# A change to a kernel

A Trainium2 kernel in Tile. Each change is traced through the code before it is run; then its result is given, and at the end why.

## The inputs

From the reference program:

~~~python
D_MODEL = 1024
BATCH = 1
SEQ = 1024
DEPTH = 1
N_MIXERS = 2
D_FF = 4 * D_MODEL
EPS = 1e-6
GLA_HEADS = 4
GLA_DK = D_MODEL // 2
GLA_DV = D_MODEL
GLA_HEAD_K = GLA_DK // GLA_HEADS
GLA_HEAD_V = GLA_DV // GLA_HEADS
GLA_GATE_RANK = 16
GLA_GATE_NORM = 16.0
GLA_CHUNK = 64
GLA_IN = 2 * GLA_DK + 2 * GLA_DV + GLA_GATE_RANK
FOX_HEADS = 16
FOX_HEAD_DIM = D_MODEL // FOX_HEADS
FOX_BLOCK = 128
FOX_IN = 3 * D_MODEL + FOX_HEADS + D_MODEL
kernel_name = "gla_fox_interleaved_hybrid"
_drawn_inputs = setup_inputs
def setup_inputs(seed: int = 0) -> dict:
    key = jax.random.key(seed)
    ks = jax.random.split(key, 24)
    f32 = jnp.float32
    nrm = lambda k, shape, fan_in: jax.random.normal(k, shape, f32) * (fan_in ** -0.5)
    gain = lambda k, n: 1.0 + 0.05 * jax.random.normal(k, (n,), f32)
    return {
        "x": jax.random.normal(ks[0], (BATCH, SEQ, D_MODEL), f32),
        "l0_norm_mix": gain(ks[1], D_MODEL),
        "l0_w_in": nrm(ks[2], (D_MODEL, GLA_IN), D_MODEL),
        "l0_w_gk_up": nrm(ks[3], (GLA_GATE_RANK, GLA_DK), GLA_GATE_RANK),
        "l0_b_gk": 0.1 * jax.random.normal(ks[4], (GLA_DK,), f32),
        "l0_g_onorm": gain(ks[5], GLA_HEAD_V),
        "l0_w_out": nrm(ks[6], (GLA_DV, D_MODEL), GLA_DV),
        "l0_norm_ffn": gain(ks[7], D_MODEL),
        "l0_w_ff1": nrm(ks[8], (D_MODEL, D_FF), D_MODEL),
        "l0_w_ff2": nrm(ks[9], (D_FF, D_MODEL), D_FF),
        "l1_norm_mix": gain(ks[10], D_MODEL),
        "l1_w_in": nrm(ks[11], (D_MODEL, FOX_IN), D_MODEL),
        "l1_b_f": jax.random.uniform(ks[12], (FOX_HEADS,), f32, 1.0, 5.0),
        "l1_g_q": gain(ks[13], FOX_HEAD_DIM),
        "l1_g_k": gain(ks[14], FOX_HEAD_DIM),
        "l1_w_out": nrm(ks[15], (D_MODEL, D_MODEL), D_MODEL),
        "l1_norm_ffn": gain(ks[16], D_MODEL),
        "l1_w_ff1": nrm(ks[17], (D_MODEL, D_FF), D_MODEL),
        "l1_w_ff2": nrm(ks[18], (D_FF, D_MODEL), D_FF),
        "final_norm": gain(ks[19], D_MODEL),
    }
def setup_inputs(seed=0):
    import zlib
    import numpy as np
    out = dict(_drawn_inputs(seed))
    spreads = {}
    factors = {}
    for name, (base, spread) in spreads.items():
        noise = np.random.default_rng([zlib.crc32(name.encode()), seed]).standard_normal(out[name].shape)
        drawn = base * np.exp(spread * noise) if base else spread * noise
        out[name] = __import__('jax').numpy.asarray(drawn.astype(out[name].dtype))
    for name, factor in factors.items():
        out[name] = (out[name] * factor).astype(out[name].dtype)
    return out
~~~

## The kernel

This version passes the check below.

~~~python
from contextlib import ExitStack
import concourse.bass as bass
import concourse.tile as tile
from concourse import mybir
from concourse._compat import with_exitstack
from concourse.masks import make_identity
F32 = mybir.dt.float32
F32R = mybir.dt.float32r
BF16 = mybir.dt.bfloat16
U16 = mybir.dt.uint16
I32 = mybir.dt.int32
AF = mybir.ActivationFunctionType
ALU = mybir.AluOpType
P = 128
T = 1024
D = 1024
KT = D // P
TT = T // P
H = 4
DV = 256
FF = 4096
NF = FF // P
EPS = 1e-6
GN = 1.0 / 16.0
QS = 128.0 ** -0.5
MID = 63
LEVELS = (64, 32, 16, 8, 4, 2, 1)
RANGE = 960.0
def order_after(tc, inst, other):
    tc.add_manual_dep(
        inst.ins, other.ins.name,
        mybir.DependencyInfo(mybir.DependencyClass.Sync, mybir.DependencyReason.DATA),
        reason="memory of the earlier phase",
    )
def pairs(a, b, span=None):
    n, m = span or len(a), len(b)
    i = j = 0
    while i < len(a) or j < m:
        if j * n <= i * m and j < m or i == len(a):
            b[j]()
            j += 1
        else:
            a[i]()
            i += 1
@with_exitstack
def hybrid_trunk(ctx: ExitStack, tc: tile.TileContext, x, xT, w_head, w_r, w_gk, w_up,
                 w_out, w_ff1, w_ff2, vecs, g_fin, out):
    nc = tc.nc
    act, dve, pe, pool = nc.scalar, nc.vector, nc.tensor, nc.gpsimd
    sb = ctx.enter_context(tc.tile_pool(name="sb", bufs=1))
    ps = ctx.enter_context(tc.tile_pool(name="ps", bufs=1, space=bass.MemoryType.PSUM))
    act.preload_act_table_set("natural_log_exp_and_others")
    BUFS = dict(big=4, raw=2, w8=3, v8=2, qk=5, og=8, L=2, t4=3, at=1, t2=2, c4=2,
                S=1, Shl=1, on=2, wup=1, st=8, mm=5, gl=3)
    SHAPE = dict(big=[P, 8, 512], raw=[P, 1024], w8=[P, 2, 1024], v8=[P, 2, 1024], qk=[P, 1024],
                 og=[P, 1024], L=[P, 2, 512], t4=[P, 2, 512], at=[P, 512], t2=[P, 512],
                 c4=[P, 1024], S=[P, DV], Shl=[P, 2, DV], on=[P, DV], wup=[P, 512], st=[P, 8],
                 mm=[P, 512], gl=[P, 512])
    count = [0]
    def new(tag, dtype=F32):
        count[0] += 1
        pool_ = ps if tag in ("mm", "gl") else sb
        return pool_.tile(SHAPE[tag], dtype, tag=tag, bufs=BUFS[tag], name=f"{tag}{count[0]}")
    def f32(ap):
        return ap.bitcast(F32)
    def flat(ap):
        return ap.rearrange("p a b -> p (a b)")
    def mm(o, w, m, start, stop):
        pe.matmul(o, w, m, start=start, stop=stop)
    def mm3(o, whi, wlo, mhi, mlo, start, stop):
        mm(o, whi, mhi, start, False)
        mm(o, whi, mlo, False, False)
        mm(o, wlo, mhi, False, stop)
    def split(hi, lo, src):
        act.activation(hi, src, AF.Copy)
        dve.tensor_tensor(lo, src, f32(hi), op=ALU.subtract)
    vec = sb.tile([P, 30], F32, name="vec")
    nc.scalar.dma_start(vec[:, 0:22], vecs)
    g_mix, b_gk, g_on, g_ffn = vec[:, 0:8], vec[:, 8:12], vec[:, 12:14], vec[:, 14:22]
    one, eps, nb_gk = vec[:, 22:23], vec[:, 23:24], vec[:, 24:28]
    pool.memset(one, 1.0)
    pool.memset(eps, EPS)
    pool.tensor_scalar(nb_gk, b_gk, -1.0, None, op0=ALU.mult)
    ident = sb.tile([P, P], F32, name="ident")
    make_identity(nc, ident)
    ones = sb.tile([P, P], F32, name="ones")
    pool.memset(ones, 1.0)
    cmask = sb.tile([P, 1, P], F32, name="cmask")
    pool.memset(cmask, 1.0)
    pool.affine_select(cmask[:, 0, :], cmask[:, 0, :], [[1, P]], ALU.is_ge, 0.0, base=0, channel_multiplier=-1)
    top = sb.tile([P, 8 * H], F32, name="top")
    def rstd_of(y, ss, n, cnt):
        st = new("st")
        a, t = st[:, 0:n], new("st")[:, 0:n]
        act.activation(y, ss, AF.Ln, scale=1.0 / cnt, bias=eps)
        act.activation(y, y, AF.Exp, scale=-0.5)
        dve.tensor_scalar(a, ss, 1.0 / cnt, EPS, op0=ALU.mult, op1=ALU.add)
        dve.tensor_tensor(t, y, y, op=ALU.mult)
        dve.scalar_tensor_tensor(t, t, -0.5, a, op0=ALU.mult, op1=ALU.mult)
        dve.scalar_tensor_tensor(y, t, 1.5, y, op0=ALU.add, op1=ALU.mult)
    def bc(ap, shape):
        return ap.to_broadcast(shape)
    def unit(src, tag="w8", cuts=1):
        raw = new("raw")
        hl = new(tag, F32R)
        with tc.high_priority():
            n = 1024 // cuts
            for c in range(cuts):
                cs = slice(c * n, (c + 1) * n)
                nc.sync.dma_start(raw[:, cs], src[:, cs])
                split(hl[:, 0, cs], hl[:, 1, cs], raw[:, cs])
        return hl
    def run(general):
        stat = {n: sb.tile([P, w], F32, tag=n, bufs=1, name=f"{n}{int(general)}")
                for n, w in dict(ss1=8, rstd1=8, ss2=8, rstd2=8, ss3=16, rstd3=8).items()}
        ss1, rstd1, ss2, rstd2, ss3, rstd3 = (stat[n] for n in ("ss1", "rstd1", "ss2", "rstd2", "ss3", "rstd3"))
        xs = [[new("big", F32R) for hl in range(2)] for hf in range(2)]
        def X(hf, hl, kt):
            return xs[hf][hl][:, kt, :]
        def xtok(t, hl, kt):
            return xs[t // 4][hl][:, kt, (t % 4) * P:(t % 4) * P + P]
        def load_x(kt):
            raw = new("og")
            g = g_mix[:, kt:kt + 1]
            for hf in range(2):
                r = raw[:, hf * 512:(hf + 1) * 512]
                if kt == 0:
                    nc.scalar.dma_start(r, xT[kt * P:(kt + 1) * P, hf * 512:(hf + 1) * 512])
                elif hf == 0:
                    nc.scalar.dma_start(raw, xT[kt * P:(kt + 1) * P, :])
                dve.tensor_scalar(X(hf, 0, kt), r, g, None, op0=ALU.mult)
                dve.scalar_tensor_tensor(X(hf, 1, kt), r, g, f32(X(hf, 0, kt)), op0=ALU.mult, op1=ALU.subtract)
        pq = [new("mm") for _ in range(2)]
        pk = [new("mm") for _ in range(2)]
        pv = [new("mm")] + [new("gl") for _ in range(3)]
        u = None
        for kt in range(KT):
            if kt % 2 == 0:
                u = unit(w_head[0, kt // 2], cuts=2 if kt == 0 else 1)
            load_x(kt)
            w = [u[:, hl, (kt % 2) * 512:(kt % 2) * 512 + 512] for hl in range(2)]
            st, sp = kt == 0, kt == KT - 1
            for hf in range(2):
                for o, c0 in ((pq, 0), (pk, P)):
                    mm3(o[hf], w[0][:, c0:c0 + P], w[1][:, c0:c0 + P], X(hf, 0, kt), X(hf, 1, kt), st, sp)
                for t in range(4 * hf, 4 * hf + 4):
                    o = pv[t // 2][:, (t % 2) * DV:(t % 2) * DV + DV]
                    mm3(o, xtok(t, 0, kt), xtok(t, 1, kt), w[0][:, 256:512], w[1][:, 256:512],
                        st and t % 2 == 0, sp and t % 2 == 1)
        for t in range(TT):
            xr = new("og")
            nc.sync.dma_start(xr, x[t * P:(t + 1) * P, :])
            act.activation(xr, xr, AF.Square, accum_out=ss1[:, t:t + 1])
        rstd_of(rstd1, ss1, 8, D)
        rbc = new("c4")
        for hf in range(2):
            dg = new("t2")
            pb = new("mm")
            for c in range(4):
                cs = slice(c * P, c * P + P)
                dve.tensor_scalar(dg[:, cs], ident, rstd1[:, hf * 4 + c:hf * 4 + c + 1], None, op0=ALU.mult)
                mm(pb[:, cs], ones, dg[:, cs], True, True)
            act.activation(rbc[:, hf * 512:(hf + 1) * 512], pb, AF.Copy)
        def half(hf):
            return slice(hf * 512, hf * 512 + 512)
        def evac_q(dst, hf, p_, scale):
            if scale is None:
                dve.tensor_tensor(dst[:, half(hf)], p_, rbc[:, half(hf)], op=ALU.mult)
            else:
                dve.scalar_tensor_tensor(dst[:, half(hf)], p_, scale, rbc[:, half(hf)], op0=ALU.mult, op1=ALU.mult)
        def evac_v(v8, t, p_):
            c = t % 4
            dst = [v8[:, hl, c * DV:(c + 1) * DV] for hl in range(2)]
            act.activation(dst[0], p_, AF.Copy, scale=rstd1[:, t:t + 1])
            dve.scalar_tensor_tensor(dst[1], p_, rstd1[:, t:t + 1], f32(dst[0]), op0=ALU.mult, op1=ALU.subtract)
        q, k, A, v, og = {}, {}, {}, {}, {}
        q[0], k[0] = new("qk"), new("qk")
        for hf in range(2):
            evac_q(q[0], hf, pq[hf], QS)
            evac_q(k[0], hf, pk[hf], None)
        for hf in range(2):
            v[0, hf] = new("v8", F32R)
            for t in range(4 * hf, 4 * hf + 4):
                evac_v(v[0, hf], t, pv[t // 2][:, (t % 2) * DV:(t % 2) * DV + DV])
        wgr = new("og")
        nc.sync.dma_start(wgr[:, 0:128], w_gk)
        wgs = new("og", F32R)
        wgr3 = wgr[:, 0:128].rearrange("p (k r) -> p k r", r=16)
        wgs5 = wgs.rearrange("p (k g b r) -> p k g b r", k=8, g=4, b=2)
        for g in range(4):
            split(wgs5[:, :, g, 0, :], wgs5[:, :, g, 1, :], wgr3)
        wur = new("og")
        for g in range(8):
            nc.sync.dma_start(wur[g * 16:(g + 1) * 16, 0:512], w_up)
        wus = new("wup", F32R)
        act.activation(wus, wur[:, 0:512], AF.Copy)
        for r0 in (32, 96):
            rs = slice(r0, r0 + 32)
            dve.tensor_tensor(wus[rs, :], wur[rs, 0:512], f32(wus[rs, :]), op=ALU.subtract)
        gk = new("c4", F32R)
        for hf in range(2):
            pg = new("mm")
            for kt in range(KT):
                for hl in range(2):
                    mm(pg, wgs[:, kt * P:(kt + 1) * P], X(hf, hl, kt), kt == 0 and hl == 0, kt == KT - 1 and hl == 1)
            tg = new("t2")
            dve.tensor_tensor(tg, pg, rbc[:, half(hf)], op=ALU.mult)
            act.activation(gk[:, half(hf)], tg, AF.Copy)
            dve.tensor_tensor(gk[64:128, half(hf)], tg[64:128, :], f32(gk[64:128, half(hf)]), op=ALU.subtract)
        ops = {}
        state = {}
        def gate(h, hf):
            if hf == 0:
                A[h] = new("qk")
            zp = new("gl")
            mm(zp, wus[:, h * P:(h + 1) * P], gk[:, half(hf)], True, True)
            l, r = new("t2"), new("t2")
            act.activation(l, zp, AF.Abs, bias=b_gk[:, h:h + 1])
            act.activation(l, l, AF.Exp, scale=-1.0)
            act.activation(l, l, AF.Ln, bias=one)
            act.activation(r, zp, AF.Relu, scale=-1.0, bias=nb_gk[:, h:h + 1])
            dve.tensor_tensor(r, r, l, op=ALU.add)
            ah = A[h][:, half(hf)]
            for c in range(4):
                cs = slice(c * P, c * P + P)
                dve.tensor_tensor_scan(ah[:, cs], ones, r[:, cs], 0.0, op0=ALU.mult, op1=ALU.add)
        def chunks(ap):
            return ap.rearrange("p (c t) -> p c t", t=P)
        def prep_fast(h, hf):
            a = chunks(A[h][:, half(hf)])
            L = new("L")
            lq, lk = L[:, 0, :], L[:, 1, :]
            dve.tensor_tensor(chunks(lq), a, bc(a[:, :, MID:MID + 1], [P, 4, P]), op=ALU.subtract)
            act.activation(lk, lq, AF.Exp, scale=GN)
            act.activation(lq, lq, AF.Exp, scale=-GN)
            e = state[h, hf] = new("st")
            e3 = e.rearrange("p (b c) -> p b c", b=2)
            act.activation(e3[:, 0, :].unsqueeze(2), a[:, :, MID:MID + 1], AF.Exp, scale=-GN)
            pool.tensor_copy(e3[:, 1, :].unsqueeze(2), chunks(lq)[:, :, P - 1:P])
            pool.tensor_copy(top[:, 8 * h + 4 * hf:8 * h + 4 * hf + 4].unsqueeze(2), a[:, :, P - 1:P])
            dve.tensor_tensor(lq, lq, q[h][:, half(hf)], op=ALU.mult)
            dve.tensor_tensor(lk, lk, k[h][:, half(hf)], op=ALU.mult)
            dp = new("gl")
            for c in range(4):
                cs = slice(c * P, c * P + P)
                mm(dp[:, cs], lk[:, cs], lq[:, cs], True, True)
            at = new("at")
            dve.tensor_tensor(chunks(at), chunks(dp), bc(cmask, [P, 4, P]), op=ALU.mult)
            finish_prep(h, hf, at, lq, lk)
        def finish_prep(h, hf, at, lq, lk):
            ah, qb, kd = (new("t4", F32R) for _ in range(3))
            split(ah[:, 0, :], ah[:, 1, :], at)
            split(qb[:, 0, :], qb[:, 1, :], lq)
            kp = new("gl")
            for c in range(4):
                cs = slice(c * P, c * P + P)
                pe.transpose(kp[:, cs], lk[:, cs], ident)
            split(kd[:, 0, :], kd[:, 1, :], kp)
            ops[h, hf] = ah, qb, kd
        def prep_general(h, hf):
            a = A[h][:, half(hf)]
            qh, kh = q[h][:, half(hf)], k[h][:, half(hf)]
            at = new("at")
            pool.memset(at, 0.0)
            dp = new("gl")
            for c in range(4):
                cs = slice(c * P, c * P + P)
                mm(dp[:, cs], kh[:, cs], qh[:, cs], True, True)
            dve.copy_predicated(chunks(at), bc(ident.bitcast(I32).unsqueeze(1), [P, 4, P]), chunks(dp))
            for s in LEVELS:
                nb = 64 // s
                L = new("L")
                lq, lk = L[:, 0, :], L[:, 1, :]
                a3 = a.rearrange("p (n t) -> p n t", t=2 * s)
                d3 = lq.rearrange("p (n t) -> p n t", t=2 * s)
                q3 = qh.rearrange("p (n t) -> p n t", t=2 * s)
                dve.tensor_tensor(d3, a3, bc(a3[:, :, s - 1:s], [P, 4 * nb, 2 * s]), op=ALU.subtract)
                act.activation(d3[:, :, s:], d3[:, :, s:], AF.Exp, scale=-GN)
                act.activation(d3[:, :, :s], d3[:, :, :s], AF.Exp, scale=GN)
                dve.tensor_tensor(lk, lq, kh, op=ALU.mult)
                dve.tensor_tensor(d3[:, :, s:], d3[:, :, s:], q3[:, :, s:], op=ALU.mult)
                lp = new("gl")
                for c in range(4):
                    mm(lp[:, c * 64:(c + 1) * 64], lk[:, c * P:(c + 1) * P], d3[:, c * nb:(c + 1) * nb, s:], True, True)
                a4 = at.rearrange("p (c n t) -> p c n t", c=4, t=2 * s)[:, :, :, s:]
                m4 = bc(level_mask[s].bitcast(U16).rearrange("p o (n t) -> p o n t", t=s), [P, 4, nb, s])
                dve.copy_predicated(a4, m4, lp[:, 0:256].rearrange("p (c n t) -> p c n t", c=4, t=s))
            L = new("L")
            lq, lk = L[:, 0, :], L[:, 1, :]
            act.activation(lq, a, AF.Exp, scale=-GN)
            e = state[h, hf] = new("st")
            e3 = e.rearrange("p (b c) -> p b c", b=2)
            pool.memset(e3[:, 0, :], 1.0)
            pool.tensor_copy(e3[:, 1, :].unsqueeze(2), chunks(lq)[:, :, P - 1:P])
            dve.tensor_tensor(lq, lq, qh, op=ALU.mult)
            dve.tensor_tensor(chunks(lk), chunks(a), bc(chunks(a)[:, :, P - 1:P], [P, 4, P]), op=ALU.subtract)
            act.activation(lk, lk, AF.Exp, scale=GN)
            dve.tensor_tensor(lk, lk, kh, op=ALU.mult)
            finish_prep(h, hf, at, lq, lk)
        def chunk(h, c):
            hf, cc = c // 4, c % 4
            (ah, qb, kd), v8 = ops[h, hf], v[h, hf]
            ks = slice(cc * P, cc * P + P)
            vs = slice(cc * DV, cc * DV + DV)
            o_, s_ = new("gl"), None
            o = o_[:, 0:DV]
            if c > 0:
                S = state[h, "S"]
                mm3(o, qb[:, 0, ks], qb[:, 1, ks], S[:, 0, :], S[:, 1, :], True, False)
            mm3(o, ah[:, 0, ks], ah[:, 1, ks], v8[:, 0, vs], v8[:, 1, vs], c == 0, True)
            if c < TT - 1:
                s_ = o_[:, DV:2 * DV]
                mm3(s_, kd[:, 0, ks], kd[:, 1, ks], v8[:, 0, vs], v8[:, 1, vs], True, True)
                e = state[h, hf].rearrange("p (b c) -> p b c", b=2)
                if general:
                    g_here, g_next = e[:, 1, cc:cc + 1], None
                else:
                    en = state[h, (c + 1) // 4].rearrange("p (b c) -> p b c", b=2)
                    g_here, g_next = state.get((h, "g")), new("st")[:, 0:1]
                    pool.tensor_tensor(g_next, e[:, 1, cc:cc + 1], en[:, 0, (c + 1) % 4:(c + 1) % 4 + 1], op=ALU.mult)
                    state[h, "g"] = g_next
                if c == 0:
                    state[h, "Z"] = new("S")
                    dve.tensor_copy(state[h, "Z"], s_)
                else:
                    dve.scalar_tensor_tensor(state[h, "Z"], state[h, "Z"], g_here, s_, op0=ALU.mult, op1=ALU.add)
                S = state[h, "S"] = new("Shl", F32R)
                Z = state[h, "Z"]
                if general:
                    split(S[:, 0, :], S[:, 1, :], Z)
                else:
                    act.activation(S[:, 0, :], Z, AF.Copy, scale=g_next)
                    dve.scalar_tensor_tensor(S[:, 1, :], Z, g_next, f32(S[:, 0, :]), op0=ALU.mult, op1=ALU.subtract)
            if c == 0:
                og[2 * h], og[2 * h + 1] = new("og"), new("og")
            ss = new("st")
            on = new("on")
            act.activation(on, o, AF.Square, accum_out=ss[:, 0:1])
            rstd_of(ss[:, 1:2], ss[:, 0:1], 1, DV)
            act.activation(on, o, AF.Copy, scale=ss[:, 1:2])
            tp = new("gl")
            for j in range(2):
                pe.transpose(tp[:, j * P:(j + 1) * P], on[:, j * P:(j + 1) * P], ident)
            for j in range(2):
                act.activation(og[2 * h + j][:, c * P:(c + 1) * P], tp[:, j * P:(j + 1) * P], AF.Copy,
                               scale=g_on[:, j:j + 1])
        prep = prep_general if general else prep_fast
        def gla_steps(h):
            res = [lambda hf=hf: gate(h, hf) for hf in range(2)]
            if not general:
                res += [lambda hf=hf: prep(h, hf) for hf in range(2)]
            for hf in range(2):
                if general:
                    res.append(lambda hf=hf: prep(h, hf))
                res += [lambda c=c: chunk(h, c) for c in range(4 * hf, 4 * hf + 4)]
            return res
        def proj(u, hf):
            p_ = new("mm")
            for kt in range(KT):
                ws = slice(kt * P, (kt + 1) * P)
                mm3(p_, u[:, 0, ws], u[:, 1, ws], X(hf, 0, kt), X(hf, 1, kt), kt == 0, kt == KT - 1)
            return p_
        def q_steps(h):
            box = {}
            def go(which, hf):
                if hf == 0:
                    box["u"] = unit(w_head[h, which])
                    (q, k)[which][h] = new("qk")
                evac_q((q, k)[which][h], hf, proj(box["u"], hf), (QS, None)[which])
            return [lambda w=w, hf=hf: go(w, hf) for w in range(2) for hf in range(2)]
        def v_steps(h):
            box = {}
            def go(t):
                if t == 0:
                    box["u"] = [unit(w_head[h, 2]), unit(w_head[h, 3])]
                if t % 4 == 0:
                    v[h, t // 4] = new("v8", F32R)
                p_ = new("mm")
                for kt in range(KT):
                    u = box["u"][kt // 4]
                    ws = slice((kt % 4) * DV, (kt % 4 + 1) * DV)
                    mm3(p_[:, 0:DV], xtok(t, 0, kt), xtok(t, 1, kt), u[:, 0, ws], u[:, 1, ws], kt == 0, kt == KT - 1)
                evac_v(v[h, t // 4], t, p_[:, 0:DV])
            return [lambda t=t: go(t) for t in range(TT)]
        def r_steps(h):
            box = {}
            def go(j, hf):
                if hf == 0:
                    box[j] = unit(w_r[2 * h + j])
                rr, e = new("t2"), new("t2")
                dve.tensor_tensor(rr, proj(box[j], hf), rbc[:, half(hf)], op=ALU.mult)
                act.activation(e, rr, AF.Exp, scale=-1.0)
                act.activation(e, e, AF.Ln, bias=one)
                act.activation(e, e, AF.Exp, scale=-1.0)
                dve.tensor_tensor(rr, rr, e, op=ALU.mult)
                o = og[2 * h + j][:, half(hf)]
                box["last"] = dve.tensor_tensor(o, o, rr, op=ALU.mult)
                return box["last"]
            return [lambda j=j, hf=hf: go(j, hf) for hf in range(2) for j in range(2)]
        pairs(gla_steps(0), q_steps(1) + v_steps(1))
        pairs(gla_steps(1), q_steps(2) + r_steps(0) + v_steps(2))
        pairs(gla_steps(2), q_steps(3) + r_steps(1) + v_steps(3))
        pairs(gla_steps(3), r_steps(2))
        last = [f() for f in r_steps(3)][1]
        ogs = [[new("big", F32R) for hl in range(2)] for hf in range(2)]
        for hf in range(2):
            for i in range(8):
                split(ogs[hf][0][:, i, :], ogs[hf][1][:, i, :], og[i][:, half(hf)])
        x1 = {}
        wtags = ["w8", "w8", "w8", "v8", "v8"]
        wn = [0]
        def unit2(src):
            wn[0] += 1
            return unit(src, wtags[(wn[0] - 1) % 5])
        def out_proj(hf, dh, units):
            for c in range(4):
                t = hf * 4 + c
                if t not in x1:
                    x1[t] = new("qk") if t < 5 else flat(new("L" if t < 7 else "t4"))
                    order_after(tc, nc.sync.dma_start(x1[t], x[t * P:(t + 1) * P, :]), last)
                p_ = new("mm")
                ks = slice(c * P, c * P + P)
                for kt in range(KT):
                    u = units[kt // 2]
                    ws = slice((kt % 2) * 512, (kt % 2) * 512 + 512)
                    mm3(p_, ogs[hf][0][:, kt, ks], ogs[hf][1][:, kt, ks], u[:, 0, ws], u[:, 1, ws],
                        kt == 0, kt == KT - 1)
                xd = x1[t][:, half(dh)]
                dve.tensor_tensor(xd, p_, xd, op=ALU.add)
        x1t = {}
        def X1(hf, hl, kt):
            if hf == 0:
                return x1t[0, hl, kt // 2][:, half(kt % 2)]
            return x1t[1, hl][:, kt, :]
        def norm2(hf):
            xn = []
            for c in range(4):
                t = hf * 4 + c
                xt = flat(new("t4")) if c < 2 else new("c4")
                act.activation(xt, x1[t], AF.Square, accum_out=ss2[:, t:t + 1])
                rstd_of(rstd2[:, t:t + 1], ss2[:, t:t + 1], 1, D)
                dve.tensor_scalar(xt, x1[t], rstd2[:, t:t + 1], None, op0=ALU.mult)
                xn.append(xt)
            for kt in range(KT):
                if hf == 0 and kt % 2 == 0:
                    x1t[0, 0, kt // 2], x1t[0, 1, kt // 2] = new("og", F32R), new("og", F32R)
                elif hf == 1 and kt == 0:
                    x1t[1, 0], x1t[1, 1] = new("big", F32R), new("big", F32R)
                p_ = new("gl")
                for c in range(4):
                    pe.transpose(p_[:, c * P:(c + 1) * P], xn[c][:, kt * P:(kt + 1) * P], ident)
                hi, lo = X1(hf, 0, kt), X1(hf, 1, kt)
                act.activation(hi, p_, AF.Copy, scale=g_ffn[:, kt:kt + 1])
                dve.scalar_tensor_tensor(lo, p_, g_ffn[:, kt:kt + 1], f32(hi), op0=ALU.mult, op1=ALU.subtract)
        wo0 = [unit2(w_out[i]) for i in range(4)]
        out_proj(0, 0, wo0)
        wo1 = [unit2(w_out[4 + i]) for i in range(4)]
        out_proj(0, 1, wo1)
        norm2(0)
        out_proj(1, 1, wo1)
        wo0 = [unit2(w_out[i]) for i in range(4)]
        out_proj(1, 0, wo0)
        norm2(1)
        gfin = None
        NB = NF // 2
        for b in range(NB):
            u1 = [unit2(w_ff1[2 * b + f]) for f in range(2)]
            a = new("big", F32R).rearrange("p (f l h) t -> p f l h t", f=2, l=2)
            for hf in range(2):
                for f in range(2):
                    p_ = new("mm")
                    for kt in range(KT):
                        ws = slice(kt * P, (kt + 1) * P)
                        mm3(p_, u1[f][:, 0, ws], u1[f][:, 1, ws], X1(hf, 0, kt), X1(hf, 1, kt), kt == 0, kt == KT - 1)
                    r = new("t2" if (2 * hf + f) % 3 != 2 else "at")
                    act.activation(r, p_, AF.Relu)
                    dve.tensor_tensor(r, r, r, op=ALU.mult)
                    split(a[:, f, 0, hf, :], a[:, f, 1, hf, :], r)
            u2 = [unit2(w_ff2[2 * b + f]) for f in range(2)]
            if b == NB - 1:
                gfin = new("c4")
                nc.sync.dma_start(gfin, g_fin)
            for t in range(TT):
                ks = slice((t % 4) * P, (t % 4) * P + P)
                y = flat(new("t4")) if b == NB - 1 else None
                for dh in range(2):
                    p_ = new("mm")
                    for f in range(2):
                        mm3(p_, a[:, f, 0, t // 4, ks], a[:, f, 1, t // 4, ks],
                            u2[f][:, 0, half(dh)], u2[f][:, 1, half(dh)], f == 0, f == 1)
                    xd = x1[t][:, half(dh)]
                    dve.tensor_tensor(xd, p_, xd, op=ALU.add)
                    if b == NB - 1:
                        act.activation(y[:, half(dh)], xd, AF.Square, accum_out=ss3[:, 2 * t + dh:2 * t + dh + 1])
                if b == NB - 1:
                    ss = ss3[:, 2 * t:2 * t + 1]
                    dve.tensor_tensor(ss, ss, ss3[:, 2 * t + 1:2 * t + 2], op=ALU.add)
                    rstd_of(rstd3[:, t:t + 1], ss, 1, D)
                    for dh in range(2):
                        dve.scalar_tensor_tensor(y[:, half(dh)], x1[t][:, half(dh)], rstd3[:, t:t + 1],
                                                 gfin[:, half(dh)], op0=ALU.mult, op1=ALU.mult)
                        nc.sync.dma_start(out[t * P:(t + 1) * P, half(dh)], y[:, half(dh)])
    run(False)
    over = new("st")
    dve.tensor_reduce(over[:, 0:1], top, axis=mybir.AxisListType.X, op=ALU.max)
    dve.tensor_scalar(over[:, 1:2], over[:, 0:1], RANGE, None, op0=ALU.is_gt)
    pf = new("gl")
    mm(pf[:, 0:1], ones, over[:, 1:2], True, True)
    flag = sb.tile([P, 1], I32, name="flag")
    dve.tensor_copy(flag, pf[:, 0:1])
    go_general = nc.values_load(flag[0:1, 0:1], min_val=0, max_val=P)
    with tc.If(go_general > 0):
        level_mask = {}
        masks = new("on").bitcast(BF16)
        pool.memset(masks, 1.0)
        for n, s in enumerate(LEVELS):
            nb = 64 // s
            m = masks[:, n * 64:(n + 1) * 64].unsqueeze(1)
            mv = m.rearrange("p o (b t) -> p (o b) t", t=s)
            pool.affine_select(mv, mv, [[-2 * s, nb], [0, s]], ALU.is_ge, 0.0, base=0, channel_multiplier=1)
            pool.affine_select(mv, mv, [[2 * s, nb], [0, s]], ALU.is_ge, 0.0, base=s - 1, channel_multiplier=-1)
            level_mask[s] = m
        run(True)
def lay_out(inputs):
    import numpy as np
    def f(name):
        return np.asarray(inputs[name])
    x = f("x").reshape(T, D)
    w_in = f("l0_w_in")
    wq, wk, wv, wr, wg = (w_in[:, a:b] for a, b in ((0, 512), (512, 1024), (1024, 2048), (2048, 3072), (3072, 3088)))
    def stat(w):
        return w.reshape(KT, P, -1).transpose(1, 0, 2)
    w_head = np.empty((H, 4, P, 1024), np.float32)
    h0 = np.concatenate([wq[:, :P], wk[:, :P], wv[:, :DV]], axis=1)
    w_head[0] = h0.reshape(4, 2, P, 512).transpose(0, 2, 1, 3).reshape(4, P, 1024)
    for h in range(1, H):
        w_head[h, 0] = stat(wq[:, h * P:(h + 1) * P]).reshape(P, 1024)
        w_head[h, 1] = stat(wk[:, h * P:(h + 1) * P]).reshape(P, 1024)
        w_head[h, 2:] = wv[:, h * DV:(h + 1) * DV].reshape(2, 4, P, DV).transpose(0, 2, 1, 3).reshape(2, P, 1024)
    w_r = wr.reshape(KT, P, 8, P).transpose(2, 1, 0, 3).reshape(8, P, 1024)
    w_out = f("l0_w_out").reshape(4, 2, P, 2, 512).transpose(3, 0, 2, 1, 4).reshape(8, P, 1024)
    w_ff1 = f("l0_w_ff1").reshape(KT, P, NF, P).transpose(2, 1, 0, 3).reshape(NF, P, 1024)
    w_ff2 = f("l0_w_ff2").reshape(NF, P, 1024)
    vecs = np.concatenate([f("l0_norm_mix").reshape(8, P).T, f("l0_b_gk").reshape(4, P).T,
                           f("l0_g_onorm").reshape(2, P).T, f("l0_norm_ffn").reshape(8, P).T], axis=1)
    arrays = dict(
        x=x, xT=x.T, w_head=w_head, w_r=w_r, w_gk=stat(wg).reshape(P, 128), w_up=f("l0_w_gk_up"),
        w_out=w_out, w_ff1=w_ff1, w_ff2=w_ff2, vecs=vecs,
        g_fin=np.broadcast_to(f("final_norm").reshape(1, D), (P, D)),
    )
    return {n: np.ascontiguousarray(a) for n, a in arrays.items()}
def kernel(**inputs):
    import concourse.bacc as bacc
    from concourse.bass_utils import run_bass_kernel_spmd
    arrays = lay_out(inputs)
    nc = bacc.Bacc("TRN2", target_bir_lowering=False, num_devices=1)
    args = {n: nc.dram_tensor(f"in_{n}", a.shape, mybir.dt.from_np(a.dtype), kind="ExternalInput").ap()
            for n, a in arrays.items()}
    args["out"] = nc.dram_tensor("out_y", (T, D), F32, kind="ExternalOutput").ap()
    with tile.TileContext(nc) as tc:
        hybrid_trunk(tc, **args)
    r = run_bass_kernel_spmd(nc, [{f"in_{n}": a for n, a in arrays.items()}], core_ids=[0])
    return r.results[0]["out_y"].reshape(1, T, D)
~~~

## The check

Each version is built for the chip and then run in the instruction-level simulator with its race detector on. The run must end, and the outputs must be finite and agree with the reference within bounds. A version can fail by a data race, a semaphore race, a deadlock, NaN or inf, wrong values, a read of memory that it has not written, or a refusal by the build. The simulator fills memory that was never written with NaN and refuses most reads of bytes that still belong to an earlier tile. Tile gives a tile its slot at its first write; tiles of one tag take their slots in the order in which the code first writes them, while other ready work may be reordered; a deadlock over slots is found when the kernel is built.

## Change 1, to the kernel above

~~~diff
--- before.py
+++ after.py
@@ -51,7 +51,7 @@
     ps = ctx.enter_context(tc.tile_pool(name="ps", bufs=1, space=bass.MemoryType.PSUM))
     act.preload_act_table_set("natural_log_exp_and_others")
     BUFS = dict(big=4, raw=2, w8=3, v8=2, qk=5, og=8, L=2, t4=3, at=1, t2=2, c4=2,
-                S=1, Shl=1, on=2, wup=1, st=8, mm=5, gl=3)
+                S=1, Shl=1, on=2, wup=1, st=8, mm=4, gl=4)
     SHAPE = dict(big=[P, 8, 512], raw=[P, 1024], w8=[P, 2, 1024], v8=[P, 2, 1024], qk=[P, 1024],
                  og=[P, 1024], L=[P, 2, 512], t4=[P, 2, 512], at=[P, 512], t2=[P, 512],
                  c4=[P, 1024], S=[P, DV], Shl=[P, 2, DV], on=[P, DV], wup=[P, 512], st=[P, 8],
@@ -90,13 +90,15 @@
     pool.affine_select(cmask[:, 0, :], cmask[:, 0, :], [[1, P]], ALU.is_ge, 0.0, base=0, channel_multiplier=-1)
     top = sb.tile([P, 8 * H], F32, name="top")
     def rstd_of(y, ss, n, cnt):
-        st = new("st")
-        a, t = st[:, 0:n], new("st")[:, 0:n]
+        m, t = new("st")[:, 0:n], new("st")[:, 0:n]
         act.activation(y, ss, AF.Ln, scale=1.0 / cnt, bias=eps)
         act.activation(y, y, AF.Exp, scale=-0.5)
-        dve.tensor_scalar(a, ss, 1.0 / cnt, EPS, op0=ALU.mult, op1=ALU.add)
-        dve.tensor_tensor(t, y, y, op=ALU.mult)
-        dve.scalar_tensor_tensor(t, t, -0.5, a, op0=ALU.mult, op1=ALU.mult)
+        dve.tensor_scalar(m, ss, -0.5 / cnt, -0.5 * EPS, op0=ALU.mult, op1=ALU.add)
+        if n == 1:
+            dve.scalar_tensor_tensor(t, y, y, m, op0=ALU.mult, op1=ALU.mult)
+        else:
+            dve.tensor_tensor(t, y, y, op=ALU.mult)
+            dve.tensor_tensor(t, t, m, op=ALU.mult)
         dve.scalar_tensor_tensor(y, t, 1.5, y, op0=ALU.add, op1=ALU.mult)
     def bc(ap, shape):
         return ap.to_broadcast(shape)
@@ -125,19 +127,19 @@
             for hf in range(2):
                 r = raw[:, hf * 512:(hf + 1) * 512]
                 if kt == 0:
-                    nc.scalar.dma_start(r, xT[kt * P:(kt + 1) * P, hf * 512:(hf + 1) * 512])
+                    nc.sync.dma_start(r, xT[kt * P:(kt + 1) * P, hf * 512:(hf + 1) * 512])
                 elif hf == 0:
-                    nc.scalar.dma_start(raw, xT[kt * P:(kt + 1) * P, :])
+                    nc.sync.dma_start(raw, xT[kt * P:(kt + 1) * P, :])
                 dve.tensor_scalar(X(hf, 0, kt), r, g, None, op0=ALU.mult)
                 dve.scalar_tensor_tensor(X(hf, 1, kt), r, g, f32(X(hf, 0, kt)), op0=ALU.mult, op1=ALU.subtract)
         pq = [new("mm") for _ in range(2)]
         pk = [new("mm") for _ in range(2)]
-        pv = [new("mm")] + [new("gl") for _ in range(3)]
+        pv = [new("gl") for _ in range(4)]
         u = None
         for kt in range(KT):
+            load_x(kt)
             if kt % 2 == 0:
                 u = unit(w_head[0, kt // 2], cuts=2 if kt == 0 else 1)
-            load_x(kt)
             w = [u[:, hl, (kt % 2) * 512:(kt % 2) * 512 + 512] for hl in range(2)]
             st, sp = kt == 0, kt == KT - 1
             for hf in range(2):
@@ -240,6 +242,9 @@
             pool.tensor_copy(top[:, 8 * h + 4 * hf:8 * h + 4 * hf + 4].unsqueeze(2), a[:, :, P - 1:P])
             dve.tensor_tensor(lq, lq, q[h][:, half(hf)], op=ALU.mult)
             dve.tensor_tensor(lk, lk, k[h][:, half(hf)], op=ALU.mult)
+            ops[h, hf] = lq, lk
+        def scores_fast(h, hf):
+            lq, lk = ops[h, hf]
             dp = new("gl")
             for c in range(4):
                 cs = slice(c * P, c * P + P)
@@ -334,40 +339,55 @@
             if c == 0:
                 og[2 * h], og[2 * h + 1] = new("og"), new("og")
             ss = new("st")
-            on = new("on")
+            on = ops["on", c % 2] = new("on")
             act.activation(on, o, AF.Square, accum_out=ss[:, 0:1])
             rstd_of(ss[:, 1:2], ss[:, 0:1], 1, DV)
             act.activation(on, o, AF.Copy, scale=ss[:, 1:2])
+        def chunk_out(h, c):
+            on = ops["on", c % 2]
             tp = new("gl")
             for j in range(2):
                 pe.transpose(tp[:, j * P:(j + 1) * P], on[:, j * P:(j + 1) * P], ident)
             for j in range(2):
                 act.activation(og[2 * h + j][:, c * P:(c + 1) * P], tp[:, j * P:(j + 1) * P], AF.Copy,
                                scale=g_on[:, j:j + 1])
-        prep = prep_general if general else prep_fast
         def gla_steps(h):
-            res = [lambda hf=hf: gate(h, hf) for hf in range(2)]
-            if not general:
-                res += [lambda hf=hf: prep(h, hf) for hf in range(2)]
-            for hf in range(2):
-                if general:
-                    res.append(lambda hf=hf: prep(h, hf))
-                res += [lambda c=c: chunk(h, c) for c in range(4 * hf, 4 * hf + 4)]
-            return res
-        def proj(u, hf):
-            p_ = new("mm")
-            for kt in range(KT):
+            if general:
+                return [[lambda: gate(h, 0)], [lambda: gate(h, 1)]] + [
+                    f for hf in range(2) for f in
+                    [[lambda hf=hf: prep_general(h, hf)]] +
+                    [[lambda c=c: chunk(h, c), lambda c=c: chunk_out(h, c)] for c in range(4 * hf, 4 * hf + 4)]]
+            return [[lambda: gate(h, 0), lambda: gate(h, 1)],
+                    [lambda: prep_fast(h, 0)],
+                    [lambda: scores_fast(h, 0), lambda: prep_fast(h, 1)],
+                    [lambda: chunk(h, 0)],
+                    [lambda: chunk(h, 1), lambda: chunk_out(h, 0)],
+                    [lambda: chunk(h, 2), lambda: chunk_out(h, 1)],
+                    [lambda: chunk(h, 3), lambda: chunk_out(h, 2)],
+                    [lambda: scores_fast(h, 1), lambda: chunk_out(h, 3)],
+                    [lambda: chunk(h, 4)],
+                    [lambda: chunk(h, 5), lambda: chunk_out(h, 4)],
+                    [lambda: chunk(h, 6), lambda: chunk_out(h, 5)],
+                    [lambda: chunk(h, 7), lambda: chunk_out(h, 6)],
+                    [lambda: chunk_out(h, 7)]]
+        def proj(box, u, hf, part):
+            if part == 0:
+                box["p"] = new("mm")
+            for kt in range(4 * part, 4 * part + 4):
                 ws = slice(kt * P, (kt + 1) * P)
-                mm3(p_, u[:, 0, ws], u[:, 1, ws], X(hf, 0, kt), X(hf, 1, kt), kt == 0, kt == KT - 1)
-            return p_
+                mm3(box["p"], u[:, 0, ws], u[:, 1, ws], X(hf, 0, kt), X(hf, 1, kt), kt == 0, kt == KT - 1)
+            return box["p"]
         def q_steps(h):
             box = {}
-            def go(which, hf):
-                if hf == 0:
+            def go(which, hf, part):
+                if hf == 0 and part == 0:
                     box["u"] = unit(w_head[h, which])
                     (q, k)[which][h] = new("qk")
-                evac_q((q, k)[which][h], hf, proj(box["u"], hf), (QS, None)[which])
-            return [lambda w=w, hf=hf: go(w, hf) for w in range(2) for hf in range(2)]
+                p_ = proj(box, box["u"], hf, part)
+                if part == 1:
+                    evac_q((q, k)[which][h], hf, p_, (QS, None)[which])
+            return [lambda w=w, hf=hf, part=part: go(w, hf, part)
+                    for w in range(2) for hf in range(2) for part in range(2)]
         def v_steps(h):
             box = {}
             def go(t):
@@ -384,24 +404,38 @@
             return [lambda t=t: go(t) for t in range(TT)]
         def r_steps(h):
             box = {}
-            def go(j, hf):
-                if hf == 0:
+            def go(j, hf, part):
+                if hf == 0 and part == 0:
                     box[j] = unit(w_r[2 * h + j])
-                rr, e = new("t2"), new("t2")
-                dve.tensor_tensor(rr, proj(box[j], hf), rbc[:, half(hf)], op=ALU.mult)
-                act.activation(e, rr, AF.Exp, scale=-1.0)
-                act.activation(e, e, AF.Ln, bias=one)
-                act.activation(e, e, AF.Exp, scale=-1.0)
-                dve.tensor_tensor(rr, rr, e, op=ALU.mult)
-                o = og[2 * h + j][:, half(hf)]
-                box["last"] = dve.tensor_tensor(o, o, rr, op=ALU.mult)
-                return box["last"]
-            return [lambda j=j, hf=hf: go(j, hf) for hf in range(2) for j in range(2)]
-        pairs(gla_steps(0), q_steps(1) + v_steps(1))
-        pairs(gla_steps(1), q_steps(2) + r_steps(0) + v_steps(2))
-        pairs(gla_steps(2), q_steps(3) + r_steps(1) + v_steps(3))
-        pairs(gla_steps(3), r_steps(2))
-        last = [f() for f in r_steps(3)][1]
+                p_ = proj(box, box[j], hf, part)
+                if part == 1:
+                    rr, e = new("t2"), new("t2")
+                    dve.tensor_tensor(rr, p_, rbc[:, half(hf)], op=ALU.mult)
+                    act.activation(e, rr, AF.Exp, scale=-1.0)
+                    act.activation(e, e, AF.Ln, bias=one)
+                    act.activation(e, e, AF.Exp, scale=-1.0)
+                    dve.tensor_tensor(rr, rr, e, op=ALU.mult)
+                    o = og[2 * h + j][:, half(hf)]
+                    return dve.tensor_tensor(o, o, rr, op=ALU.mult)
+            return [lambda j=j, hf=hf, part=part: go(j, hf, part)
+                    for hf in range(2) for j in range(2) for part in range(2)]
+        def all_of(fs):
+            return lambda: [f() for f in fs]
+        vs = {h: v_steps(h) for h in range(1, H)}
+        fill = {0: q_steps(1) + vs[1][:4],
+                1: vs[1][4:] + q_steps(2) + r_steps(0) + vs[2][:4],
+                2: vs[2][4:] + q_steps(3) + r_steps(1) + vs[3][:4],
+                3: vs[3][4:] + r_steps(2)}
+        for h in range(H):
+            pairs([all_of(fs) for fs in gla_steps(h)], fill[h])
+        last = [f() for f in r_steps(3)][3]
+        if not general:
+            over = new("st")
+            dve.tensor_reduce(over[:, 0:1], top, axis=mybir.AxisListType.X, op=ALU.max)
+            dve.tensor_scalar(over[:, 1:2], over[:, 0:1], RANGE, None, op0=ALU.is_gt)
+            pf = new("gl")
+            mm(pf[:, 0:1], ones, over[:, 1:2], True, True)
+            dve.tensor_copy(flag, pf[:, 0:1])
         ogs = [[new("big", F32R) for hl in range(2)] for hf in range(2)]
         for hf in range(2):
             for i in range(8):
@@ -482,7 +516,7 @@
                 nc.sync.dma_start(gfin, g_fin)
             for t in range(TT):
                 ks = slice((t % 4) * P, (t % 4) * P + P)
-                y = flat(new("t4")) if b == NB - 1 else None
+                y = new("og") if b == NB - 1 else None
                 for dh in range(2):
                     p_ = new("mm")
                     for f in range(2):
@@ -500,14 +534,8 @@
                         dve.scalar_tensor_tensor(y[:, half(dh)], x1[t][:, half(dh)], rstd3[:, t:t + 1],
                                                  gfin[:, half(dh)], op0=ALU.mult, op1=ALU.mult)
                         nc.sync.dma_start(out[t * P:(t + 1) * P, half(dh)], y[:, half(dh)])
+    flag = sb.tile([P, 1], I32, name="flag")
     run(False)
-    over = new("st")
-    dve.tensor_reduce(over[:, 0:1], top, axis=mybir.AxisListType.X, op=ALU.max)
-    dve.tensor_scalar(over[:, 1:2], over[:, 0:1], RANGE, None, op0=ALU.is_gt)
-    pf = new("gl")
-    mm(pf[:, 0:1], ones, over[:, 1:2], True, True)
-    flag = sb.tile([P, 1], I32, name="flag")
-    dve.tensor_copy(flag, pf[:, 0:1])
     go_general = nc.values_load(flag[0:1, 0:1], min_val=0, max_val=P)
     with tc.If(go_general > 0):
         level_mask = {}
~~~

### Trace

1. Hunks in order.
- `BUFS`: PSUM tags go from `mm=5, gl=3` to `mm=4, gl=4`, 8 banks either way.
- `rstd_of`: -0.5 is folded into `m`. For n == 1, `y` serves as the per-partition scalar.
- `load_x`: its loads move from the scalar queue to sync and are issued before `unit`.
- `pv`: one `mm` plus three `gl` becomes four `gl`.
- `prep_fast` is cut into `prep_fast` and `scores_fast`. `ops[h, hf]` holds `(lq, lk)` in between.
- `chunk` is cut into `chunk` and `chunk_out`, with `ops["on", c % 2]` carrying `on`.
- `gla_steps` returns lists of groups. `proj`, `q_steps` and `r_steps` are cut in two parts. V steps are spread over two heads.
- The range flag is computed inside `run(False)` before `ogs`, and `flag` is allocated before `run`.
- `y` in the last block moves from `t4` to `og`.

2. PSUM space. All tiles are `[P, 512]` fp32, 2 KiB, one bank. 4 + 4 = 8 banks, which is the per-partition count the Trainium skill gives for PSUM. It fits, with no bank outside the two tags.

3. `rstd_of` values. `m = -0.5*ss/cnt - 0.5*EPS = -0.5*a`. For n = 1, `(y*y)*m = -0.5*a*y*y`; for n = 8, two tensor_tensor ops give the same. Then `(t + 1.5)*y`. The algebra matches the old form. All operands are fp32 in SBUF on the Vector engine, and both `st` tiles are written before they are read. Closed by `op0=ALU.add`.

4. Who holds the `mm` slots in the first projection? `pq` makes two and `pk` two, and `pv` now makes none. First writes at kt = 0: hf = 0 writes `pq[0]` and `pk[0]`; hf = 1 writes `pq[1]` and `pk[1]`. That is 4 of 4 slots. Each accumulates through kt = 7 (`sp = kt == KT - 1`). The four `gl` slots hold `pv[0..3]`, two token blocks each.

5. What is the next `mm` tile? After the `rstd1` statistics, the unaltered loop runs:
`pb = new("mm")`, then `mm(pb[:, cs], ones, dg[:, cs], True, True)`, then `act.activation(rbc[:, hf * 512:(hf + 1) * 512], pb, AF.Copy)`.
No hunk covers these lines: the hunk starting at old line 125 ends inside the kt loop, and the next one starts in `prep_fast`, both with the same offset of +2. So `pb` for hf = 0 is the fifth `mm` tile, and its first write needs one of the four slots freed.

6. When can a slot of `pq` or `pk` be freed? A tile is released only after all its accessors. The readers are `evac_q(q[0], hf, pq[hf], QS)` and `evac_q(k[0], hf, pk[hf], None)`. Both branches of `evac_q` read `rbc[:, half(hf)]`:
- `dve.scalar_tensor_tensor(dst[:, half(hf)], p_, scale, rbc[:, half(hf)], ...)`
- `dve.tensor_tensor(dst[:, half(hf)], p_, rbc[:, half(hf)], op=ALU.mult)`

For hf = 0 that half of `rbc` is written by the activation that reads `pb` of hf = 0. For hf = 1 it is the `pb` of hf = 1, a later `mm` tile still. No other instruction reads `pq` or `pk`.

7. The cycle with numbers: first write of `pb`(0) waits for 1 of 4 `mm` slots. Release of `pq[0]` or `pk[0]` waits for evac with `rbc[:, 0:512]`, whose writer waits for `pb`(0). Release of `pq[1]` or `pk[1]` waits for `rbc[:, 512:1024]`, whose writer waits for `pb`(1), which follows `pb`(0) in the tag. Every holder depends on the waiting tile.

8. Could reordering open it, as in the version before? There the five `mm` slots were held by `pq`, `pk` and `pv[0]`. `evac_v` of t = 0 and t = 1 reads only `p_`, `rstd1` and its own output, never `rbc`. It could be scheduled ahead and free `pv[0]`'s slot for `pb`. That explains why 5 sufficed. Now the same `evac_v` frees a `gl` slot, and without `offset=` slots are shared only within a tag. The escape is gone on every schedule.

9. Does tracing reach the scheduler, or does a Python error or refused operand come earlier?
- `flag` is bound before `run(False)` is called, and `tensor_copy(flag, pf[:, 0:1])` is a Vector read of PSUM with an SBUF output, as before.
- `r_steps(3)` yields 8 calls ordered hf, j, part. Index 3 is hf = 0, j = 1, part = 1, which returns an instruction. So `last` is valid for `order_after`, and it names the same op as the old index 1.
- `proj(box, ...)` with part = 0 creates `box["p"]` and part = 1 continues it, with adjacent calls in each list.
- `chunk(h, 3)` reads `state[h, 1]`, set by `prep_fast(h, 1)` in group 2.
- `scores_fast(h, 1)` replaces `(lq, lk)` with the triple through `finish_prep` before `chunk(h, 4)`.

Nothing there stops the trace.

10. Remaining places, briefly.
- V timing: `fill[1]` has 4 + 8 + 8 + 4 = 24 entries against 13 groups. `pairs` issues `b` while `j*13 <= i*24`, so before group 2 at least 4 entries are done and `v[1, 1]` exists well before `chunk(1, 4)` at group 8. `fill[1]`'s last four entries, which write `v[2, 0]`, start at j = 20, issued from i = 11. `v[1, 0]` had its last read in `chunk(1, 3)` at group 6, so that slot is free.
- `on` has 2 bufs: in the fast path `chunk(c)` comes before `chunk_out(c - 1)`, except at c = 4, and the next `new("on")` comes after it, so at most two are live and `c % 2` picks the right one.
- `L` has 2 bufs: `prep_fast(h, 1)` keeps one while half 0 finishes, which fits.
- `y` in `og`: in the last block, `x1t[0, ...]` holds 8 of 8 `og` slots until the hf = 0 reads of `w_ff1` finish. These precede the y writes and depend on none of them, so slots come free.
- `load_x` on sync shares the HWDGE path, and Tile supplies its waits.

11. Weighing. The slot cycle of steps 4 to 8 is certain, independent of timing, and is met in the first run's opening phase as slots are assigned at build. No other fault was found that comes ahead of it. The forecast is a deadlock over the `mm` slots, with `pb` never getting its bank.

Verdict before the run: it deadlocks (chance of passing: 3 in 100).

### Result

The version deadlocked.

~~~text
DeadlockException: Deadlock detected!
Tile mm41_491 (needed by I-493, InstMatmult from kernel.py::69) is waiting for a slot of tag 'mm' of pool 'ps' (bufs=4); all of that tag's slots are held by mm5_89, mm6_90, mm7_91, mm8_92.
Tile w8135_969 (needed by I-971, InstActivation from kernel.py::75) is waiting for a slot of tag 'w8' of pool 'sb' (bufs=3); all of that tag's slots are held by w8133_964, w858_604, w898_789.
Tile raw209_1468 (needed by I-1470, InstDMACopy from kernel.py::112) is waiting for a slot of tag 'raw' of pool 'sb' (bufs=2); all of that tag's slots are held by raw134_968, raw186_1351.
If the tiles on a line above must be live at the same time, raise bufs= for their tag or give some of them another tag.
  line 588, in kernel: with tile.TileContext(nc) as tc:
~~~

## Trying a fix

Steps 4 to 8 found it: `mm41_491` is `pb` of hf = 0, and holders `mm5_89` to `mm8_92` are `pq` and `pk`. The `w8` and `raw` lines likely follow from that stall. `pb` needs a `gl` bank, which `evac_v` can free without `rbc`.

~~~diff
--- before.py
+++ after.py
@@ -158,5 +158,5 @@
         for hf in range(2):
             dg = new("t2")
-            pb = new("mm")
+            pb = new("gl")
             for c in range(4):
                 cs = slice(c * P, c * P + P)
~~~

`evac_v` for t = 0 and 1 needs only `pv[0]`, `rstd1` and a `v8` tile, so it can run ahead and free a `gl` bank for `pb`; then `rbc` lets `evac_q` release the `mm` banks. The 4 + 4 bank split stays. The risk is that the escape rests on reordering, as it did in the passing version, and that later slot orders were hidden by this stop; the counts of `qk`, `v8`, `st` and `og` recount as sufficient. Chance of passing: 87 in 100.

The patched version passed the check.

The pass confirms that a `gl` bank opens the cycle: the build now finishes, and no other line of change 1 fails the check. It does not test each count in the forecast on its own, and the patched version was not run on a chip. The patch cures the fault and keeps the 4 + 4 split. It moves `pb` from tag `mm` to tag `gl`, where its first write again waits for `evac_v`, as it did before change 1.

## Why change 1 failed

The deciding rule is that, without `offset=`, a slot is shared only within a tag and freed after the last use of its tile; it comes from Tile's slot handling and the message. Before the change, `pv[0]` was the fifth `mm` tile. Its `evac_v` readers need `rstd1` but not `rbc`, so that slot could be freed for `pb` although the code writes `evac_v` later. Moving `pv[0]` out while `mm` was cut from 5 to 4 took that protection away.

On a chip. The build stops while the instructions are being ordered, so no program exists and nothing reaches a chip.

The trace in hindsight. The forecast was right. Steps 4 to 8 decided it, step 6 above all: both branches of `evac_q` need `rbc`, whose writer needs `pb`. Step 5 rightly used the hunk offsets to show that the `pb` lines were untouched. The recount of step 10 holds: 24 entries, 4 issued before group 2, the last four starting at i = 11. Its other reuse checks (`on`, `L`, `og`, `v8`) and the `rstd_of` algebra of step 3 were out of reach of the first run, which stopped at the deadlock. The patched version differs by one line and passes, which agrees with them as a whole but singles out none. No second fault showed.

To carry over. When tiles are moved between tags, or a tag's `bufs` is cut, take the next tile of that tag that finds no free slot and check whether all the remaining uses of some holder can run without that tile or a later one of the tag.
